# A change to a kernel

A Trainium2 kernel in Tile. Each change is traced through the code before it is run; then its result is given, and at the end why.

## The inputs

From the reference program:

~~~python
D_MODEL = 1024
BATCH = 1
SEQ = 1024
DEPTH = 1
HEAD_DIM = 64
HEADS_PER_GROUP = 8
DILATED_GROUPS = ((128, 1), (512, 4), (2048, 16))
N_GROUPS = len(DILATED_GROUPS)
N_ATTN_HEADS = N_GROUPS * HEADS_PER_GROUP
ATTN_W = N_ATTN_HEADS * HEAD_DIM
ATTN_OUT_W = HEADS_PER_GROUP * HEAD_DIM
BLOCK = 128
REL_BUCKETS = 32
REL_MAX_DISTANCE = 2048
CONV_CHANNELS = D_MODEL
CONV_WIDTH = 31
FFN_HIDDEN = -(-8 * D_MODEL // (3 * 256)) * 256
IN_W = 3 * ATTN_W + 2 * CONV_CHANNELS + 2 * D_MODEL
RMS_EPS = 1e-6
LN_EPS = 1e-5
NEG_INF = -1e30
kernel_name = "hybrid_dilated_attn_conformer_conv_gated_block"
_drawn_inputs = setup_inputs
def setup_inputs(seed: int = 0) -> dict:
    key = jax.random.key(seed)
    ks = jax.random.split(key, 20)
    f32 = jnp.float32
    def nrm(k, shape, scale):
        return jax.random.normal(k, shape, f32) * scale
    def gain(k, shape):
        return 1.0 + 0.05 * jax.random.normal(k, shape, f32)
    return {
        "x": jax.random.normal(ks[0], (BATCH, SEQ, D_MODEL), f32),
        "rel_bias_table": nrm(ks[1], (REL_BUCKETS, N_ATTN_HEADS), 0.2),
        "g_pre_mix": gain(ks[2], (DEPTH, D_MODEL)),
        "w_in": nrm(ks[3], (DEPTH, D_MODEL, IN_W), D_MODEL ** -0.5),
        "b_glu": nrm(ks[4], (DEPTH, 2 * CONV_CHANNELS), 0.02),
        "w_dw": nrm(ks[5], (DEPTH, CONV_WIDTH, CONV_CHANNELS), CONV_WIDTH ** -0.5),
        "b_dw": nrm(ks[6], (DEPTH, CONV_CHANNELS), 0.02),
        "g_conv_ln": gain(ks[7], (DEPTH, CONV_CHANNELS)),
        "b_conv_ln": nrm(ks[8], (DEPTH, CONV_CHANNELS), 0.02),
        "w_conv_out": nrm(ks[9], (DEPTH, CONV_CHANNELS, D_MODEL), CONV_CHANNELS ** -0.5),
        "b_conv_out": nrm(ks[10], (DEPTH, D_MODEL), 0.02),
        "w_attn_out": nrm(ks[11], (DEPTH, ATTN_OUT_W, D_MODEL), ATTN_OUT_W ** -0.5),
        "w_mix_out": nrm(ks[12], (DEPTH, D_MODEL, D_MODEL), D_MODEL ** -0.5),
        "g_post_mix": gain(ks[13], (DEPTH, D_MODEL)),
        "g_pre_ffn": gain(ks[14], (DEPTH, D_MODEL)),
        "w_ffn_in": nrm(ks[15], (DEPTH, D_MODEL, 2 * FFN_HIDDEN), D_MODEL ** -0.5),
        "w_ffn_out": nrm(ks[16], (DEPTH, FFN_HIDDEN, D_MODEL), FFN_HIDDEN ** -0.5),
        "g_post_ffn": gain(ks[17], (DEPTH, D_MODEL)),
    }
def setup_inputs(seed=0):
    import zlib
    import numpy as np
    out = dict(_drawn_inputs(seed))
    spreads = {}
    factors = {'b_glu': 3.046, 'b_conv_ln': 3.637}
    for name, (base, spread) in spreads.items():
        noise = np.random.default_rng([zlib.crc32(name.encode()), seed]).standard_normal(out[name].shape)
        drawn = base * np.exp(spread * noise) if base else spread * noise
        out[name] = __import__('jax').numpy.asarray(drawn.astype(out[name].dtype))
    for name, factor in factors.items():
        out[name] = (out[name] * factor).astype(out[name].dtype)
    return out
~~~

## The kernel

This version passes the check below. Parts that the changes do not touch are left out, as marked.

~~~python
from contextlib import ExitStack
from collections import deque
import math
import concourse.bass as bass
import concourse.tile as tile
from concourse import mybir
from concourse._compat import with_exitstack
F32 = mybir.dt.float32
F32R = mybir.dt.float32r
AF = mybir.ActivationFunctionType
OP = mybir.AluOpType
AX = mybir.AxisListType
T = 1024
D = 1024
KT = 8
H = 512
FF = 2816
FT = FF // 128
TAPS = 31
# ... lines 20 to 35 left out
C_PRE, C_BU, C_BG, C_DW, C_BDW = 0, 8, 16, 24, 24 + 8 * TAPS
# ... lines 37 to 41 left out
class Build:
    def __init__(self, ctx, tc, aps):
        self.tc, self.nc = tc, tc.nc
        self.__dict__.update(aps)
        self.small = ctx.enter_context(tc.tile_pool(name="small", bufs=1))
# ... lines 47 to 55 left out
    def slot(self, dt=F32, shape=None):
# ... lines 57 to 61 left out
    def half(self, dt=F32):
        self.uid += 1
        return self.pool.tile([128, 512], dt, tag="c", bufs=NHALF, name=f"c{self.uid}")
# ... lines 65 to 72 left out
    def bank(self, tag="g"):
        self.uid += 1
        return self.psum.tile([128, 512], F32, tag=tag, bufs=self.tags[tag], name=f"p{self.uid}")
    def tiny(self, n, tag, bufs):
        self.uid += 1
        return self.small.tile([128, n], F32, tag=tag, bufs=bufs, name=f"{tag}{self.uid}")
# ... lines 79 to 83 left out
    def later(self, n, step):
        self.plan.setdefault(self.ticks + n, []).append(step)
    def tick(self):
        self.ticks += 1
        for step in self.plan.pop(self.ticks, ()):
# ... lines 89 to 91 left out
        for e in list(self.gens):
# ... lines 93 to 95 left out
            try:
                e[1] = next(e[0]) or 0
# ... lines 98 to 100 left out
    def beat(self):
        if self.fine is None:
            return
        self.credit += self.RATE
        while self.credit >= 1 and self.fine is not None:
            self.credit -= 1
            if next(self.fine, self) is self:
                self.fine = None
    T, sums = None, None
    def first_sums(self, e):
        while self.T is None:
            next(e[0])
        self.sums = e
    def finish(self, e):
        if e in self.gens:
            for _ in e[0]:
# ... lines 117 to 131 left out
    def part(self, i, c):
        nc = self.nc
        if self.jobs[i][2] in ("values", "second"):
# ... lines 135 to 204 left out
    def weights(self, i):
        J = self.jobs
        def after(j):
            j += 1
            while j + 1 < len(J) and J[j + 1][2] in ("second", "row2"):
                j += 1
            return j
        j = after(i - 1) if i == 0 or J[i][2] not in ("second", "row2") else i
# ... lines 213 to 217 left out
        return self.hl.pop(i)
    def timed(self, now, then, load, split):
# ... lines 220 to 224 left out
        return [self.hl.pop(i) for i in now]
# ... lines 226 to 243 left out
    def unit(self, w, rhs, nk):
        nc = self.nc
        ps = self.bank()
        hi, lo = w
        for kt in range(nk):
# ... lines 249 to 253 left out
            for _ in range(3):
# ... lines 255 to 260 left out
        for kt in range(4):
# ... lines 262 to 267 left out
    def winograd(self, W, T, f11, f12, f21, f22):
        nc = self.nc
        X, Z = self.bank(), self.bank()
        x1, x2, v1 = self.half(), self.half(), self.half()
# ... lines 272 to 278 left out
        V = self.bank()
# ... lines 280 to 294 left out
        V = x2 = None
# ... lines 296 to 299 left out
    def quarter_sums(self, B, blocks):
        nc = self.nc
        T = {n: [] for n in ("T1", "T2", "T3", "T4")}
        T["B11"], T["B21"], T["B22"] = blocks
        def keep(name, x):
            x = self.split(x, H)
            T[name].append((x[:, :H], x[:, H:]))
        for i in range(4):
            b11, b12, b22 = B[0][i], B[1][i], B[1][i + 4]
            t1 = self.half()
            nc.vector.tensor_tensor(t1, b11, b12, op=OP.subtract)
            nc.vector.scalar_tensor_tensor(b11, t1, -1.0, b22, op0=OP.mult, op1=OP.subtract)
            keep("T1", t1)
            yield 1
            keep("T2", b11)
            yield 3
        self.T = T
        for i in range(4):
            b11, b12, b21, b22 = B[0][i], B[1][i], B[0][i + 4], B[1][i + 4]
            self.wsplit.tensor_tensor(b22, b22, b12, op=OP.subtract)
            nc.vector.scalar_tensor_tensor(b21, b11, -1.0, b21, op0=OP.mult, op1=OP.subtract)
            yield 0
            keep("T3", b22)
            yield 1
            keep("T4", b21)
            yield 0
    def rstd(self, acc, n, eps_col, gap=3):
        nc = self.nc
        nt = n // 128
        ps = self.bank("s")
        for t in range(nt):
            nc.tensor.matmul(ps[:, t:t + 1], acc[:, t * 128:(t + 1) * 128], self.mean_col,
                             start=True, stop=True)
        st = self.tiny(8, "st", 2)
        rs = self.tiny(8, "rs", 2)
        nc.scalar.activation(st[:, :nt], ps[:, :nt], AF.Sqrt, bias=eps_col)
        nc.vector.reciprocal(rs[:, :nt], st[:, :nt])
        nc.vector.tensor_tensor(st[:, :nt], rs[:, :nt], rs[:, :nt], op=OP.mult)
        nc.vector.scalar_tensor_tensor(st[:, :nt], ps[:, :nt], eps_col, st[:, :nt], op0=OP.add, op1=OP.mult)
        nc.vector.tensor_scalar(st[:, :nt], st[:, :nt], -0.5, 1.5, op0=OP.mult, op1=OP.add)
        nc.vector.tensor_tensor(rs[:, :nt], rs[:, :nt], st[:, :nt], op=OP.mult)
        yield gap
        out = []
        for b in range(0, nt, 4):
            pb = self.bank("s")
            for t in range(b, min(nt, b + 4)):
                nc.tensor.transpose(pb[:, (t - b) * 128:(t - b + 1) * 128],
                                    rs[:, t:t + 1].to_broadcast([128, 128]), self.ident)
            out.append(pb)
        return out
# ... lines 350 to 356 stand in the diff
        nc.vector.memset(self.eps_rms, RMS_EPS)
        self.eps_ln = self.small.tile([128, 1], F32, name="eps_ln")
        nc.vector.memset(self.eps_ln, LN_EPS)
        warm = self.tiny(1, "warm", 1)
        nc.scalar.activation(warm, self.eps_ln, AF.Square)
    def col(self, c):
        return self.par[:, c:c + 1]
    def bias_lines(self):
        nc = self.nc
        self.rep = []
        def load(g):
            oh = self.slot()
            nc.sync.dma_start(oh[0:33, :384], self.p_onehot[g])
            return oh
        nxt = load(0)
        tab = self.half()
        nc.gpsimd.memset(tab[32:33, :24], 1.0)
        nc.gpsimd.dma_start(tab[0:32, :24], self.p_tab)
        yield 10
        for g in range(3):
            oh, nxt = nxt, load(g + 1) if g < 2 else None
            ps = self.bank()
            nc.tensor.matmul(ps[0:8, :384], tab[0:33, g * 8:(g + 1) * 8], oh[0:33, :384],
                             start=True, stop=True)
            yield 1
            nc.scalar.copy(oh[64:72, :384], ps[0:8, :384])
            line = self.dram.tile([8, 384], F32, name=f"line{g}")
            nc.sync.dma_start(line, oh[64:72, :384])
            rep = self.dram.tile([8, 128, 384], F32, name=f"rep{g}")
            yield 10
            nc.sync.dma_start(rep, bass.AP(tensor=line.tensor, offset=line.offset,
                                           ap=[[384, 8], [0, 128], [1, 384]]))
            self.rep.append(rep)
            yield 14
    def bias_tile(self, g, hp):
        nc = self.nc
        bt = self.half()
        rep = self.rep[g]
        base = rep.offset + 2 * hp * 128 * 384
        nc.sync.dma_start(bt.rearrange("p (h c) -> p h c", h=2),
# ... lines 397 to 402 stand in the diff
        xs = [self.slot() for _ in range(KT)]
        for i in jobs:
# ... lines 405 to 415 stand in the diff
        nc.sync.dma_start(xs[1], self.xT[1])
        for x, d in w:
            nc.sync.dma_start(x[:, 256:], d[:, 256:])
# ... lines 419 to 426 stand in the diff
        def weight_parts(i, kt):
            s = slice(kt * 128, (kt + 2) * 128)
            wh, wl = W[i]
            nc.scalar.copy(wh[:, s], self.raw[jobs[i]][:, s])
            nc.vector.tensor_tensor(wl[:, s], self.raw[jobs[i]][:, s], f(wh[:, s]), op=OP.subtract)
        def square(kt):
            q = self.slot()
            nc.scalar.activation(q, xs[kt], AF.Square)
# ... lines 435 to 447 stand in the diff
                        weight_parts(i, kt)
            if kt:
                acc = square(kt - 1)
            self.hH.append(hi)
            self.hL.append(lo)
        acc = square(KT - 1)
        for i in jobs:
            del self.raw[i]
        self.load_ahead(jobs[-1] + 2)
        self.queue_split(jobs[-1] + 2)
        norm = self.rstd(acc, T, self.eps_rms)
        pb = None
        for kt in range(KT):
            s = slice(kt * 128, (kt + 1) * 128)
            for i in range(n):
                for a, b in ((W[i][0], self.hH), (W[i][0], self.hL), (W[i][1], self.hH)):
                    for hf in range(2):
# ... lines 465 to 473 stand in the diff
                except StopIteration as e:
                    pb = e.value
        self.rs = self.slot()
        for hf in range(2):
            nc.scalar.copy(self.rs[:, hf * H:(hf + 1) * H], pb[hf])
        self.xs = xs
        return banks
    def renorm(self):
        nc = self.nc
        nh, nl = [], []
        for kt in range(KT + 1):
            if kt < KT:
                nh.append(self.slot(F32R))
                x = self.xs[kt]
                nc.vector.scalar_tensor_tensor(x, x, self.gains[:, kt:kt + 1], self.rs, op0=OP.mult, op1=OP.mult)
                nc.scalar.copy(nh[kt], x)
                yield 1
            if kt:
                nl.append(self.slot(F32R))
                nc.vector.tensor_tensor(nl[-1], self.xs[kt - 1], f(nh[kt - 1]), op=OP.subtract)
                yield 2
        self.new = nh, nl
    def h_rhs(self, hf):
        s = slice(hf * H, (hf + 1) * H)
        return lambda kt: (self.hH[kt][:, s], self.hL[kt][:, s])
    def gate_out(self, j, sg, hf, ps, raw):
        nc = self.nc
        s = sg[:, hf * H:(hf + 1) * H]
        if raw:
            nc.vector.tensor_tensor(s, ps, self.rs[:, hf * H:(hf + 1) * H], op=OP.mult)
            ps = s
        nc.scalar.activation(s, ps, AF.Sigmoid, bias=self.col(C_BG + j))
    def glu_out(self, j, sg, hf, ps, raw):
        nc = self.nc
        s = sg[:, hf * H:(hf + 1) * H]
        if raw:
            t = self.half()
            nc.vector.tensor_tensor(t, ps, self.rs[:, hf * H:(hf + 1) * H], op=OP.mult)
            ps = t
        nc.vector.scalar_tensor_tensor(s, ps, self.col(C_BU + j), s, op0=OP.add, op1=OP.mult)
    def gate(self, j, job, raw=False):
        w = self.weights(job)
        sg = self.slot()
        for hf in range(2):
            self.gate_out(j, sg, hf, self.unit(w, self.h_rhs(hf), KT), raw)
        return sg
    def glu(self, j, job, sg, raw=False):
        w = self.weights(job)
        for hf in range(2):
            self.glu_out(j, sg, hf, self.unit(w, self.h_rhs(hf), KT), raw)
# ... lines 524 to 526 left out
    def conv_consts(self):
        nc = self.nc
        self.nbu = self.small.tile([128, 8], F32, name="nbu")
        nc.vector.tensor_scalar(self.nbu, self.par[:, C_BU:C_BU + 8], -1.0, None, op0=OP.mult)
        w = self.par[:, C_DW:C_DW + 8 * TAPS].rearrange("p (b i) -> p b i", b=8)
# ... lines 532 to 534 left out
        nc.vector.tensor_scalar(self.bias2, self.par[:, C_BDW:C_BDW + 8], 2.0, None, op0=OP.mult)
    def conv(self):
# ... lines 537 to 543 left out
        def phases(u):
            x = u.rearrange("p (m e) -> p e m", e=2)
            s = self.half()
            nc.gpsimd.tensor_tensor(s, x[:, 0], x[:, 1], op=OP.add)
            return x[:, 0], x[:, 1], s
        nxt, src = fetch(0), None
        yield 0
        for b in range(8):
            while self.un <= b:
                yield 0
            if nxt is None:
                nxt = fetch(b)
                yield 12
            src = src or phases(nxt)
            s, nxt, ahead = src[2], None, None
            A = [self.bank("cv") for _ in range(3)]
            for j in range(16):
                if j == 8 and b < 7 and self.un > b + 1:
                    nxt = fetch(b + 1)
                if j == 14 and nxt is not None:
                    ahead = phases(nxt)
                w = (self.lag(b, 2 * j), self.lag(b, 2 * j + 1) if j < 15 else None,
                     self.pairs[:, b, j:j + 1] if j < 15 else self.lag(b, 30))
                for i in range(3):
                    if w[i] is None:
                        continue
                    if j == 0 and i == 1:
                        nc.vector.tensor_scalar(A[i], src[i], w[i], None, op0=OP.mult)
                    elif j == 0:
                        nc.vector.tensor_scalar(A[i], src[i], w[i], self.col(C_BDW + b) if i == 0 else
                                                self.bias2[:, b:b + 1], op0=OP.mult, op1=OP.add)
                    else:
                        nc.vector.scalar_tensor_tensor(A[i][:, j:], src[i][:, :H - j], w[i], A[i][:, j:],
                                                       op0=OP.mult, op1=OP.add)
# ... lines 578 to 587 left out
            self.later(8, lambda b=b, o=o: nc.sync.dma_start(self.d_conv[b], o))
            if self.csum is None:
# ... lines 590 to 605 left out
    def hold(self, step):
        self.later(self.HOLD, step)
    def glu_pair(self, j, job):
# ... lines 609 to 619 left out
        def f12(z, x):
            nc.vector.tensor_tensor(x, z, x, op=OP.add)
            def rest():
                sigmoid(x)
                nc.vector.scalar_tensor_tensor(x, s[1], -1.0, x, op0=OP.mult, op1=OP.mult)
# ... lines 625 to 627 left out
        def f21(x):
            u = self.half()
            nc.scalar.activation(u, x, AF.Identity, scale=-1.0, bias=self.col(C_BU + j))
            nc.vector.tensor_tensor(u, u, s[0], op=OP.mult)
# ... lines 632 to 634 left out
    def gate_pair(self, dst, job):
# ... lines 636 to 650 left out
        def f21(x):
            o = self.half()
# ... lines 653 to 655 left out
    def qk_pair(self, g, hp, job):
# ... lines 657 to 670 left out
        def parts(y, hf, dst, scale):
            h = self.half(F32R)
            if scale is None:
                nc.scalar.copy(h, y)
                nc.vector.tensor_tensor(y.bitcast(F32R), y, f(h), op=OP.subtract)
            else:
                nc.scalar.activation(h, y, AF.Copy, scale=scale)
                nc.vector.scalar_tensor_tensor(y.bitcast(F32R), y, scale, f(h), op0=OP.mult, op1=OP.subtract)
# ... lines 679 to 682 left out
        def row1(hf):
            def g(z, x):
                y = self.half()
# ... lines 686 to 688 left out
        def f22(x, v):
            y = self.half()
            nc.vector.tensor_tensor(perm(y), nat(x), nat(v), op=OP.add)
            return lambda: parts(y, 1, dq, 0.125)
        def f21(x):
            h, l = self.half(F32R), self.half(F32R)
            nc.scalar.activation(perm(h), nat(x), AF.Copy, scale=0.125)
            nc.vector.scalar_tensor_tensor(perm(l), nat(x), 0.125, perm(f(h)), op0=OP.mult, op1=OP.subtract)
# ... lines 697 to 701 left out
    def stacks(self, g, hp):
        st = self.tiny(96, "stat", 3).rearrange("p (g u e) -> p g u e", g=3, u=8)
        return [g, hp, [[None] * 3, [None] * 3], None, st, 0]
# ... lines 705 to 723 left out
    def double(self, p, hf):
        s, top, low = slice(hf * H, (hf + 1) * H), slice(0, 64), slice(64, 128)
        for k, a, b in p[2]:
            self.nc.gpsimd.tensor_copy(a[low, s], f(a[top, s]))
            self.nc.gpsimd.tensor_copy(b[top, s], f(b[low, s]))
# ... lines 729 to 752 left out
    def v(self, g, hg, now, then):
        nc = self.nc
        W = [x for w in self.timed(now, then, 4, 16) for x in w]
        def out(i, x):
            for e in range(2):
                if g == 0:
                    nc.sync.dma_start(self.d_v[g, 2 * hg + e][:, (i - 3) * 128:(i + 1) * 128], x[:, e * H:(e + 1) * H])
                    continue
                nc.sync.dma_start(self.d_v[g, 2 * hg + e].rearrange("(t p) c -> p t c", p=128)[:, i - 3:i + 1],
                                  x.rearrange("p (t e c) -> p t e c", t=4, e=2)[:, :, e])
            if i == 7:
                self.later(8, lambda: setattr(self, "vn", self.vn + 1))
        for i in range(8):
            ps = self.bank("g" if self.normed > 8 else "gto"[i % 3])
            t = slice(i * 128, (i + 1) * 128)
            for kt in range(KT):
                w = W[kt // 2][:, kt % 2 * H:(kt % 2 + 1) * H]
                a, b = self.hH[kt][:, t], self.hL[kt][:, t]
                nc.tensor.matmul(ps, a, w, start=kt == 0, stop=kt == KT - 1, skip_group_check=True)
                nc.tensor.matmul(ps[:, 256:], b, w[:, :256], start=False, stop=kt == KT - 1, skip_group_check=True)
                if kt % 2:
                    for _ in range(6):
                        self.beat()
                w = None
                if kt % 2:
                    if i == 7:
                        W[kt // 2] = None
                    self.tick()
            nc.scalar.copy(self.vsum[:, i % 2 * H:(i % 2 + 1) * H], ps)
            if i % 2 == 0:
                continue
            if i % 4 == 1:
                x = self.ring()
            y = self.vsum.rearrange("p (t k n) -> p k t n", t=2, k=2)
            d = x[:, i % 4 // 2 * H:(i % 4 // 2 + 1) * H].rearrange("p (t n) -> p t n", t=2)
            if g == 0:
                y = y.rearrange("p k t (e c) -> p k e t c", e=2)
                d = x.rearrange("p (e t c) -> p e t c", e=2, t=4)[:, :, i % 4 - 1:i % 4 + 1]
            nc.gpsimd.tensor_tensor(d, y[:, 0], y[:, 1], op=OP.add)
            if i % 4 == 3:
                self.later(5, lambda i=i, x=x: out(i, x))
                x = None
    LT, LP = 4, 5
    added = None
    normed = 0
    def attention(self):
        live, s, total = {}, 0, 96
        order = [(g, 2 * hg + i) for hg in range(2) for g in range(3) for i in range(2)]
# ... lines 801 to 807 stand in the diff
            if s < total:
                if x is None and nxt and there():
                    x = self.values(*nxt[:2])
                if u == 8:
# ... lines 812 to 820 stand in the diff
                    cur, u, nxt, V = nxt, 0, None, []
                    self.ending = s == total - 8
                live[s] = a = {}
                self.att_s(a, cur, V, u)
                u += 1
                if u in (4, 5):
                    if len(V) < 2:
                        V.append(self.value_parts(x, u - 4))
                    if u == 5:
                        x = None
                if u == 6 and cur[0] == 2:
                    self.other_stats(cur)
                if u in (6, 7) and nxt:
                    self.double(nxt, u - 6)
                if u == 8:
                    cur[2] = cur[3] = V = None
                if u == 1:
                    if second:
                        nxt, second = second, None
                    elif order:
                        nxt = self.stacks(*order.pop(0))
                if nxt and nxt[5] < 5:
                    self.stack_load(nxt)
            if 0 <= s - 1 < total:
                self.att_e(live[s - 1])
            yield 0
            done, self.added = self.added, None
            if done:
                next(done)
            if 0 <= s - self.LT < total:
                self.att_t(live, s - self.LT)
                yield 0
            for _ in done or ():
                pass
            done = None
            if 0 <= s - self.LP < total:
                yield from self.att_p(live, s - self.LP)
            s += 1
        for _ in self.added:
            pass
        self.added = None
    def att_s(self, a, p, V, u):
        nc = self.nc
        g, hp, ops, bt, st = p[:5]
        if g == 0:
            blocks = [u - 1, u] if u else [u]
# ... lines 867 to 872 left out
        ps = self.bank("s")
# ... lines 874 to 877 left out
        sp = self.half()
# ... lines 879 to 883 left out
    def att_e(self, a):
# ... lines 885 to 887 left out
        for hh in range(2):
            nc.scalar.activation(sp[:, hh * 256:hh * 256 + n], sp[:, hh * 256:hh * 256 + n], AF.Exp, scale=-1.0,
# ... lines 890 to 899 left out
    def att_t(self, live, k):
# ... lines 901 to 905 left out
        ps = self.bank("t")
        for j, (x, i) in enumerate(items):
            c = hh * 256 + i * 128
            nc.tensor.transpose(ps[:, j * 128:(j + 1) * 128], x["sp"][:, c:c + 128], self.ident)
# ... lines 910 to 914 left out
        hi, lo = self.half(F32R), self.half(F32R)
# ... lines 916 to 918 left out
    def att_p(self, live, k):
# ... lines 920 to 922 left out
        if hh == 0:
            a["o"] = self.bank("o")
        ps = a["o"]
        hi, lo = a.pop(("pt", hh))
# ... lines 927 to 933 left out
                kb = self.place(g, kb)
                v = a["V"][kb // 4]
                c = (kb % 4) * 256 + hh * 128
                o = ps[0:cols, hh * 256 + q:hh * 256 + q + n]
                nc.tensor.matmul(o, v[:, c:c + cols], z[:, x:x + n], start=e == 0 and j == 0,
                                 stop=e == 1 and j == len(todo) - 1, skip_group_check=True)
                if j == 0:
                    yield 0
        hi = lo = v = z = None
        if hh == 0:
            return
        del live[k - 1], live[k]
        self.added = self.att_o(a, ps)
    def att_o(self, a, ps):
        nc = self.nc
        low = self.half()
        nc.scalar.copy(low[0:64], ps[64:128])
        yield
        g, hp, u = a["g"], a["hp"], a["u"]
        if u == 0:
            self.O = self.ring()
        O = self.O
        e = (8, 2, 128)[g]
        if g == 0:
            d = O.rearrange("p (c m) -> p m c", c=8)[:, u * 16:u * 16 + 32]
        elif g == 1:
            d = O.rearrange("p (e c m) -> p c m e", e=2, c=4)[:, u // 2]
        else:
            d = O[:, u * 128:u * 128 + 256].rearrange("p (c m) -> p c m", c=2)
        for h in range(2):
            x, y = (z[0:64, h * 256:(h + 1) * 256].rearrange("p (a e) -> p a e", e=e) for z in (ps, low))
            nc.vector.tensor_tensor(d[h * 64:(h + 1) * 64], x, y, op=OP.add)
        a["o"] = None
        if u == 6:
            kept = g == 2 and hp > 1
            if not kept:
                self.later(6, lambda x=self.O: nc.sync.dma_start(self.d_att[g, hp], x))
            if g == 2:
                self.merges.append(self.bg(self.merge(hp, a["p"][4], self.O if kept else None)))
            self.O = None
    def spread(self, hp, g):
        x, d = self.slot(), self.d_w[hp]
        for e in range(2):
            self.nc.sync.dma_start(x[e * 64:(e + 1) * 64], bass.AP(
                tensor=d.tensor, offset=d.offset + (2 * g + e) * T, ap=[[0, 64], [1, T]]))
        return x
# ... lines 980 to 997 stand in the diff
        yield 8 if hp > 2 else 3
        ps = self.bank("t")
        nc.tensor.transpose(ps[0:48, :128], t[:, 80:], self.ident)
        nc.scalar.copy(t[0:48], ps[0:48, :128])
        ps = None
        self.weighed += 1
        yield 1
        (nc.gpsimd if hp > 1 else nc.sync).dma_start(self.d_w[hp].rearrange("f (u p) -> (f u) p", u=8), t[0:48])
        t = None
        yield 4
        while not self.ending or hp > self.turn:
            yield 0
        def load(g):
            y = self.slot()
            nc.sync.dma_start(y, self.d_att[g, hp])
            return y
        y = load(0)
        yield 1
        x = self.spread(hp, 0)
        yield 1
        z = load(1)
        yield 1
        w = self.spread(hp, 1)
        yield 7
        self.turn += hp == 0
        while self.fine is not None or hp > self.done:
            yield 0
        nc.vector.tensor_tensor(y, y, x, op=OP.mult)
        x = None
        x = self.spread(hp, 2)
        yield 1
        nc.vector.tensor_tensor(z, z, w, op=OP.mult)
        w = None
        w = load(2) if last is None else last
        last = None
        yield 1
        nc.vector.tensor_tensor(y, y, z, op=OP.add)
        z = None
        self.turn += hp > 0
        yield 9
        self.done += 1
        nc.vector.tensor_tensor(w, w, x, op=OP.mult)
        x = None
        yield 2
        z = self.slot()
        nc.vector.tensor_tensor(z.rearrange("p (m c) -> p c m", c=8), *(a.rearrange("p (c m) -> p c m", c=8) for a in (y, w)),
# ... lines 1044 to 1056 left out
        return lambda kt: (ops[kt][:, :512], ops[kt][:, 512:])
    def conv_norm(self):
        nc = self.nc
        mean = self.slot()
        A = []
        def load():
            A.append(self.slot())
            nc.sync.dma_start(A[-1], self.d_conv[len(A) - 1])
        for _ in range(4):
            load()
        yield 3
        for hf in range(2):
            s = slice(hf * H, (hf + 1) * H)
            ps = self.bank("s")
            nc.tensor.matmul(ps, self.mean_col.to_broadcast([128, 128]), self.csum[:, s], start=True, stop=True)
            nc.scalar.copy(mean[:, s], ps)
        self.csum = None
        yield 1
        q = []
        for b in range(10):
            if b < 4:
                load()
            if b < 8:
                nc.vector.tensor_tensor(A[b], A[b], mean, op=OP.subtract)
            if 0 < b < 9:
                q.append(self.slot())
                nc.scalar.activation(q[-1], A[b - 1], AF.Square)
            if b > 2:
                p = q.pop(0)
                nc.vector.tensor_tensor(q[0], q[0], p, op=OP.add)
            p = None
            yield 3 - b % 2
        mean = None
        yield 3
        pb = yield from self.rstd(q[0], T, self.eps_ln, 6)
        rs = self.slot()
        for hf in range(2):
            nc.scalar.copy(rs[:, hf * H:(hf + 1) * H], pb[hf])
        q = None
        for b in range(9):
            if b < 8:
                nc.vector.tensor_tensor(A[b], A[b], rs, op=OP.mult)
            if b:
                a, A[b - 1] = A[b - 1], None
                nc.scalar.activation(a, a, AF.Silu, bias=self.col(C_BLN + b - 1), scale=self.col(C_GLN + b - 1))
                self.later(4, lambda b=b, a=a: nc.sync.dma_start(self.d_act[b - 1], a))
# ... lines 1103 to 1108 stand in the diff
    def conv_split(self):
        self.cop = [[], []]
        nc = self.nc
        def load():
            x = self.slot()
            for e in range(2):
                hf, b = divmod(self.cn + e, 8)
                nc.sync.dma_start(x[:, e * H:(e + 1) * H], self.d_act[b][:, hf * H:(hf + 1) * H])
            self.cn += 2
            return x
        self.cn = 0
        x = [load(), load()]
        yield 16
        for i in range(16):
            while i > 3 and not self.room:
                yield 0
            self.cop[i // 8].append(self.split(x[0][:, i % 2 * H:(i % 2 + 1) * H], H))
            if i % 2:
                x.pop(0)
            while self.cn < 16 and len(x) < (3 if self.room else 2):
                x.append(load())
            yield 2 if i < 4 else 1 + i % 2
    def rstd_rows(self, m, e):
        nc = self.nc
        v = self.tiny(4, "rr", 4)
        a, r, t = v[:, 0:1], v[:, 1:2], v[:, 2:3]
        nc.scalar.activation(t, m, AF.Sqrt, bias=e)
        nc.vector.tensor_tensor(a, m, e, op=OP.add)
        nc.vector.reciprocal(r, t)
        nc.vector.scalar_tensor_tensor(t, r, r, a, op0=OP.mult, op1=OP.mult)
        nc.vector.tensor_scalar(t, t, -0.5, 1.5, op0=OP.mult, op1=OP.add)
        nc.vector.tensor_tensor(r, r, t, op=OP.mult)
        return r
    def residual(self, banks, x, gain, out, gap=0):
        nc = self.nc
        ss = self.tiny(4, "ss", 4)
        for nh in range(2):
            nc.scalar.activation(out[:, nh * H:(nh + 1) * H], banks[nh], AF.Square, scale=ROOT, accum_out=ss[:, nh:nh + 1])
        yield gap
        nc.vector.tensor_scalar(ss[:, 2:3], ss[:, 0:1], RMS_EPS, None, op0=OP.add)
        r = self.rstd_rows(ss[:, 1:2], ss[:, 2:3])
        yield gap
        for nh in range(2):
            s = slice(nh * H, (nh + 1) * H)
            nc.vector.scalar_tensor_tensor(out[:, s], banks[nh], r, gain[:, s], op0=OP.mult, op1=OP.mult)
            yield gap
# ... lines 1155 to 1158 left out
    def mix_norm(self, tt, banks, x):
# ... lines 1160 to 1165 left out
        ss = self.tiny(4, "ss", 4)
# ... lines 1167 to 1170 left out
        if tt % 4 == 3:
            yield 8
            op, y = [], None
            for kt in range(8):
                ps = self.bank("s")
                for i in range(4):
                    nc.tensor.transpose(ps[:, i * 128:(i + 1) * 128], self.hn[tt // 4][i][:, kt * 128:(kt + 1) * 128], self.ident)
                if y is not None:
# ... lines 1179 to 1192 left out
def build(ctx, tc, aps):
    B = Build(ctx, tc, aps)
# ... lines 1195 to 1211 left out
    vj = {(g, hg): (job(aps["w_v"][2 * g + hg, 0], kind="values"), job(aps["w_v"][2 * g + hg, 1], kind="second"))
# ... lines 1213 to 1219 left out
    B.d_conv = [B.dram.tile([128, 1024], F32, name=f"dconv{b}") for b in range(8)]
    B.d_ga = [B.dram.tile([128, 1024], F32, name=f"dga{b}") for b in range(8)]
    B.d_act = [B.dram.tile([128, 1024], F32, name=f"dact{b}") for b in range(8)]
    B.d_u = [B.dram.tile([128, 1024], F32, name=f"du{b}") for b in range(8)]
    B.d_qk = {(g, hp): [B.dram.tile([256, 1024], F32, name=f"d{n}{g}{hp}") for n in "kq"]
              for g in range(3) for hp in range(4)}
    B.d_gc = [B.dram.tile([128, 1024], F32, name=f"dgc{b}") for b in range(8)]
    B.d_x2 = [B.dram.tile([128, 1024], F32, name=f"dx2{t}") for t in range(8)]
    B.d_q = {n: [B.dram.tile([128, H], F32, name=f"dq{n}_{p}") for p in range(FT // 2)]
             for n in ("A11", "A12", "A22", "S1", "S2", "S3", "S4")}
    B.d_att = {(g, hp): B.dram.tile([128, T], F32, name=f"datt{g}{hp}") for g in range(3) for hp in range(4)}
    B.d_v = {(g, hp): B.dram.tile([T, 128] if g else [128, T], F32, name=f"dv{g}{hp}") for g in range(3) for hp in range(4)}
    B.d_w = [B.dram.tile([6, T], F32, name=f"dw{p}") for p in range(4)]
    B.d_st = {(g, hp): B.dram.tile([T, 4], F32, name=f"dst{g}{hp}") for g in range(2) for hp in range(4)}
    def u_out(j, x):
        nc.sync.dma_start(B.d_u[j], x)
        B.un = j + 1
    B.vn, B.un = 0, 0
    j0 = (glu_jobs[0][0], glu_jobs[0][1], glu_jobs[1][0])
    B.banks(g=6, s=2)
    banks = B.start(j0)
    sgs = [B.slot(), B.slot()]
    for hf in range(2):
        B.gate_out(0, sgs[0], hf, banks[0][hf], True)
    for hf in range(2):
        B.glu_out(0, sgs[0], hf, banks[1][hf], True)
    u_out(0, sgs[0])
    for hf in range(2):
        B.gate_out(1, sgs[1], hf, banks[2][hf], True)
    banks = None
    B.banks(g=5, cv=3)
# ... lines 1251 to 1256 left out
    B.hH, B.hL = B.new
    xs = [[x[:, hf * H:(hf + 1) * H] for x in B.xs] for hf in range(2)]
    B.new = B.xs = B.rs = None
    h = [[(x[:, hf * H:(hf + 1) * H], y[:, hf * H:(hf + 1) * H]) for x, y in zip(B.hH, B.hL)] for hf in range(2)]
    qs = B.bg(B.quarter_sums(xs, (h[0][:4], h[0][4:], h[1][4:])))
    h = xs = None
    B.conv_consts()
    conv = B.conv()
    next(conv)
    for j in range(3, FIRST):
        u_out(j, B.glu(j, glu_jobs[j][1], B.gate(j, glu_jobs[j][0])))
    def plain_gate(n, job, early):
        w = B.weights(job) if early else B.timed([job], co[:1], 3, 9)[0]
        for hf in range(2):
            if hf and n == 7 - EARLY:
                B.later(2, lambda: setattr(B, "room", True))
            ps = B.unit(w, B.h_rhs(hf), KT)
            if early:
                s = B.half()
                nc.scalar.copy(s, ps)
                B.half_out(B.d_gc[n], hf, s)
            else:
                s = B.slot() if hf == 0 else s
                nc.scalar.copy(s[:, hf * H:(hf + 1) * H], ps)
        if not early:
            B.later(4, lambda: nc.sync.dma_start(B.d_gc[n], s))
    for n in range(EARLY):
        plain_gate(8 - EARLY + n, early[n], True)
    B.first_sums(qs)
    def beside():
        B.wsplit = nc.gpsimd
        B.conv_sums = True
        B.bg(conv)
    B.summed = beside
    B.PIECE = 4
    for j in range(FIRST, 8):
        B.glu_pair(j, glu_pairs[j - FIRST])
    for n in range(4):
        B.gate_pair(B.d_ga[2 * n:2 * n + 2], ga[n])
    for n in range(len(gc)):
        B.gate_pair(B.d_gc[2 * n:2 * n + 2], gc[n])
    B.CONV = (1, 1, 1, 0, 1)
    for g in range(3):
        for hp in range(4):
            B.qk_pair(g, hp, qkj[g, hp])
    B.T = None
    B.wsplit = nc.vector
    B.PIECE = 4
    for _ in conv:
        pass
    B.gens = [e for e in B.gens if e[0] is not conv]
    B.conv_sums = False
    while B.to_sum:
        B.channel_sum()
    assert bl not in B.gens
    B.banks(g=2, s=2, t=2, o=2)
    B.bank("s")
    B.OT, B.merges = {}, []
    cn = B.bg(B.conv_norm())
# ... lines 1316 to 1325 stand in the diff
            cs = []
            B.later(16, lambda: cs.append(B.bg(B.conv_split())))
    B.vsum = None
    B.RATE = RU
    B.PIECE = 3
    for n in range(LATE):
        plain_gate(8 - LATE - EARLY + n, late[n], False)
    B.hH = B.hL = None
    def conv_rhs(hf):
        def at(kt):
            while len(B.cop[hf]) <= kt:
                next(cs[0][0])
            x = B.cop[hf][kt]
            return x[:, :H], x[:, H:]
        return at
    mg = {}
    def gate_load(d, late=0):
        c = B.slot()
        if late:
            B.later(late, lambda: nc.sync.dma_start(c, d))
        else:
            nc.sync.dma_start(c, d)
        return c
    nxt = gate_load(B.d_gc[0], 1)
    ws = {}
    for n, hf in [(n, hf) for hf in range(2) for n in range(3)] + [(n, hf) for n in range(3, 8) for hf in range(2)]:
        if hf == 0:
            ws[n] = B.weights(co[n])
            mg[n] = nxt
            nxt = gate_load(B.d_gc[n + 1]) if n < 7 else (gate_load(B.d_ga[0]), gate_load(B.d_gc[0]))
        if B.tags["g"] == 2 and B.weighed == 4:
            B.banks(g=6, s=2)
        ps = B.unit(ws[n], conv_rhs(hf), KT)
        c = mg[n].rearrange("p (m e) -> p e m", e=2)[:, hf]
        if n >= 8 - LATE - EARLY:
            nc.scalar.activation(c, c, AF.Sigmoid)
        nc.vector.scalar_tensor_tensor(c, ps, B.col(C_BCO + n), c, op0=OP.add, op1=OP.mult)
        if hf:
            B.later(9, lambda n=n: nc.sync.dma_start(B.d_gc[n], mg.pop(n)))
            c = None
            del ws[n]
    B.finish(cs[0])
    B.cop = None
    assert B.fine is None
    for e in B.merges:
        B.finish(e)
    if B.tags["g"] == 2:
        B.banks(g=6, s=2)
    mop = [[None] * 8, [None] * 8]
    rest = lambda: None
    B.PIECE = 1
    B.wsplit = nc.gpsimd
    for n in range(8):
        B.ahead = int(n >= 5)
        w = B.weights(ao[n])
        (c, y), nxt = nxt, (gate_load(B.d_ga[n + 1]), gate_load(B.d_gc[n + 1])) if n < 7 else None
        for hf in range(2):
            s = slice(hf * H, (hf + 1) * H)
            ps = B.unit(w, lambda kt: tuple(x[:, s] for x in B.OT[kt]), 4)
            nc.vector.tensor_tensor(c[:, s], ps, c[:, s], op=OP.mult)
# ... lines 1386 to 1393 left out
    B.OT = None
    W = [B.weights(mx[0])]
    B.g_mix = B.row_gain(aps["g_mix_row"])
    B.hn, B.h2, B.h2f = [[], []], [None, None], [[], []]
    norms = []
    def load_x(tt):
        x = (B.half(), B.half())
# ... lines 1401 to 1403 left out
    B.PIECE = 2
    xt = {0: load_x(0), 1: load_x(1)}
    for tiles in ((0, 1), (2,), (3,), (4,), (5,), (6,), (7,)):
        banks = {tt: (B.bank(), B.bank()) for tt in tiles}
        for kt in range(KT):
            if len(W) == kt:
                B.ahead = int(kt < KT - 1)
                W.append(B.weights(mx[kt]))
            for tt in tiles:
                m = mop[tt // 4]
                o = (tt % 4) * 128
                for st, wt, a, b in ((m[kt][:, o:o + 128], W[kt][0], 1, 0), (m[kt][:, o:o + 128], W[kt][1], 0, 0),
                                     (m[kt][:, H + o:H + o + 128], W[kt][0], 0, 1)):
                    for nh in range(2):
                        nc.tensor.matmul(banks[tt][nh], st, wt[:, nh * H:(nh + 1) * H], start=bool(kt == 0 and a),
                                         stop=bool(kt == KT - 1 and b))
# ... lines 1420 to 1423 left out
        B.PIECE = 3
        B.ahead = 0
        m = None
        for tt in tiles:
# ... lines 1428 to 1433 left out
            norms.append(B.bg(B.mix_norm(tt, banks[tt], xt.pop(tt))))
    for e in norms[:-1]:
        B.finish(e)
    B.PIECE = 4
    held = {}
    def spill(p, name, x):
        nc.sync.dma_start(B.d_q[name][p], x)
    def sums(p, a11, a12, a21, a22):
        sub = nc.vector.tensor_tensor
        if a12 is None and a22 is None:
            s3 = B.half()
# ... lines 1445 to 1447 left out
        elif a12 is None:
# ... lines 1449 to 1453 left out
        else:
            spill(p, "A12", a12)
            s4 = B.half()
            sub(s4, a12, a11, op=OP.subtract)
            spill(p, "S4", s4)
    def ffn_half(j, hf, W):
        o = B.half()
        ps = B.unit(W[0], B.rhs(B.h2[hf]), KT)
        nc.scalar.activation(o, ps, AF.Silu)
        ps = B.unit(W[1], B.rhs(B.h2[hf]), KT)
        nc.vector.tensor_tensor(o, ps, o, op=OP.mult)
        held[j, hf] = o
    B.wsplit = nc.vector
# ... lines 1467 to 1471 left out
    B.g_mix = None
# ... lines 1473 to 1478 left out
    B.summed = lambda: None
    B.first_sums(qs)
    B.h2 = B.h2f = None
    for j in range(0, PLAIN, 2):
        def plain_sums(n, p=j // 2, q=[held.pop((j + e, hf)) for e in range(2) for hf in range(2)]):
# ... lines 1484 to 1491 left out
        for n in range(3):
            B.later(6 + 5 * n + j, lambda n=n, f=plain_sums: f(n))
# ... lines 1494 to 1503 left out
    def a_load(k):
        if k < 7 * NP:
            x = B.half()
# ... lines 1507 to 1509 left out
    def loads(k):
# ... lines 1511 to 1513 left out
        while extra and (22 - len(extra)) * 30 <= 22 * (k - LEAD + 1):
            w_load(*extra.pop(0))
# ... lines 1516 to 1519 left out
    def splits(k):
# ... lines 1521 to 1536 left out
        elif name == "B22":
            x = Wo.pop((p, 0))
            sub(x[:, R], Wo.pop((p, 1))[:, R], x[:, R], op=OP.subtract)
# ... lines 1540 to 1550 left out
    for j in range(PLAIN, FT):
# ... lines 1552 to 1560 left out
        def f12(z, x):
            nc.vector.tensor_tensor(x, z, x, op=OP.add)
            def rest():
                nc.scalar.activation(x, x, AF.Silu)
                nc.vector.scalar_tensor_tensor(x, s[1], -1.0, x, op0=OP.mult, op1=OP.mult)
# ... lines 1566 to 1570 left out
        def f21(x):
            nc.vector.scalar_tensor_tensor(s[0], x, -1.0, s[0], op0=OP.mult, op1=OP.mult)
# ... lines 1573 to 1585 left out
    B.T = None
    gain = B.row_gain(aps["g_ffn_row"])
    B.banks(y=4, x=4)
    B.bank("y")
    C = [[B.slot() for _ in range(4)], []]
    SS = [[B.tiny(4, "so", 8) for _ in range(4)] for _ in range(2)]
    def square(h, t, c, src):
        q = B.half()
        nc.scalar.activation(q, src, AF.Square, scale=ROOT, accum_out=SS[h][t][:, c:c + 1])
    def out_norm(h, t, last, gap):
# ... lines 1596 to 1600 left out
        nc.vector.tensor_tensor(o[:, s], src, gain[:, s], op=OP.mult)
# ... lines 1602 to 1604 left out
        for s in (L, R):
            nc.vector.scalar_tensor_tensor(o[:, s], o[:, s], r, x2[:, s], op0=OP.mult, op1=OP.add)
# ... lines 1607 to 1616 left out
    def left0():
        for t in range(4):
# ... lines 1619 to 1623 left out
            nc.vector.tensor_tensor(o, o, gain[:, L], op=OP.mult)
            yield 2
    def right1():
        for t in range(4):
            c = C[1][t][:, R]
            square(1, t, 1, c)
            nc.vector.tensor_tensor(c, c, gain[:, R], op=OP.mult)
# ... lines 1631 to 1638 left out
    X, Y = [B.bank("x") for _ in range(4)], None
    for i in range(7):
        if i == 1 or i == 3:
            Y = [B.bank("y") for _ in range(4)]
# ... lines 1643 to 1665 left out
        elif i == 3:
            C[1] = [B.slot() for _ in range(4)]
# ... lines 1668 to 1698 left out
def kernel(**inputs):
# ... lines 1700 to 1714 left out
    par = np.concatenate([pc(g["g_pre_mix"][0]), pc(bg[:1024]), pc(bg[1024:]), dw, pc(g["b_dw"][0]),
                          pc(g["g_conv_ln"][0]), pc(g["b_conv_ln"][0]), pc(g["b_conv_out"][0]),
                          pc(g["g_post_mix"][0]), pc(g["g_pre_ffn"][0]), pc(g["g_post_ffn"][0])], axis=1)
    assert par.shape == (128, NPAR)
# ... lines 1719 to 1727 left out
    arrays = {
        "xT": A(g["x"][0].T).reshape(8, 128, 1024),
# ... lines 1730 to 1739 left out
        "p_par": A(par),
        "p_tab": A(g["rel_bias_table"]),
        "p_onehot": onehot,
        "p_ident": np.eye(128, dtype=np.float32),
# ... lines 1744 to 1752 left out
~~~

## The check

Each version is built for the chip and then run in the instruction-level simulator with its race detector on. The run must end, and the outputs must be finite and agree with the reference within bounds. A version can fail by a data race, a semaphore race, a deadlock, NaN or inf, wrong values, a read of memory that it has not written, or a refusal by the build. The simulator fills memory that was never written with NaN and refuses most reads of bytes that still belong to an earlier tile. Tile gives a tile its slot at its first write; tiles of one tag take their slots in the order in which the code first writes them, while other ready work may be reordered; a deadlock over slots is found when the kernel is built.

## Change 1, to the kernel above

~~~diff
--- before.py
+++ after.py
@@ -350,7 +350,6 @@
     def consts(self):
         nc = self.nc
         self.ident = self.small.tile([128, 128], F32, name="ident")
-        nc.gpsimd.dma_start(self.ident, self.p_ident)
         self.mean_col = self.small.tile([128, 1], F32, name="mean_col")
         nc.vector.memset(self.mean_col, 1.0 / D)
         self.eps_rms = self.small.tile([128, 1], F32, name="eps_rms")
@@ -397,6 +396,14 @@
                           bass.AP(tensor=rep.tensor, offset=base + 127,
                                   ap=[[383, 128], [128 * 384, 2], [1, 256]]))
         return bt
+    def idle_products(self):
+        nc = self.nc
+        z = self.half()
+        nc.vector.memset(z[:, :256], 0.0)
+        z = z[:, :256].bitcast(mybir.dt.bfloat16)
+        ps = self.bank("s")
+        for _ in range(9):
+            nc.tensor.matmul(ps, z[:, :128], z, start=True, stop=True)
     def start(self, jobs):
         nc = self.nc
         n = len(jobs)
@@ -405,11 +412,12 @@
             self.raw[i] = self.slot()
         self.sent = self.queued = jobs[-1] + 1
         self.gains = self.small.tile([128, 8], F32, name="gains")
-        nc.scalar.dma_start(self.gains, self.p_par[:, C_PRE:C_PRE + 8])
+        nc.sync.dma_start(self.gains, self.p_par[:, C_PRE:C_PRE + 8])
         w = [(self.raw[i], self.jobs[i][0]) for i in jobs]
+        nc.scalar.dma_start(xs[0][:, :H], self.xT[0][:, :H])
         nc.sync.dma_start(w[0][0][:, :256], w[0][1][:, :256])
-        nc.sync.dma_start(xs[0][:, :H], self.xT[0][:, :H])
-        nc.scalar.dma_start(xs[0][:, H:], self.xT[0][:, H:])
+        self.idle_products()
+        nc.sync.dma_start(xs[0][:, H:], self.xT[0][:, H:])
         self.consts()
         for x, d in w[1:]:
             nc.sync.dma_start(x[:, :256], d[:, :256])
@@ -419,8 +427,9 @@
         w = x = None
         for kt in range(2, KT):
             nc.sync.dma_start(xs[kt], self.xT[kt])
+        nc.sync.dma_start(self.ident, self.p_ident)
         self.par = self.small.tile([128, NPAR], F32, name="par")
-        nc.gpsimd.dma_start(self.par, self.p_par)
+        nc.sync.dma_start(self.par, self.p_par)
         banks = [[self.bank() for _ in range(2)] for _ in range(n)]
         W = [(self.slot(F32R), self.slot(F32R)) for _ in range(n)]
         self.hH, self.hL, acc = [], [], None
@@ -435,13 +444,14 @@
             if acc is not None:
                 nc.vector.tensor_tensor(q, q, acc, op=OP.add)
             return q
-        weight_parts(0, 0)
         for kt in range(KT):
             hi, lo = self.slot(F32R), self.slot(F32R)
             for s in (slice(0, H), slice(H, T)) if kt == 0 else (slice(0, T),):
                 nc.scalar.activation(hi[:, s], xs[kt][:, s], AF.Copy, scale=self.gains[:, kt:kt + 1])
                 nc.vector.scalar_tensor_tensor(lo[:, s], xs[kt][:, s], self.gains[:, kt:kt + 1], f(hi[:, s]),
                                                op0=OP.mult, op1=OP.subtract)
+                if kt == 0 and s.start == 0:
+                    weight_parts(0, 0)
             if kt % 2 == 0:
                 for i in range(n):
                     if kt or i:
@@ -465,9 +475,9 @@
                         nc.tensor.matmul(banks[i][hf], a[:, s], b[kt][:, hf * H:(hf + 1) * H],
                                          start=kt == 0 and a is W[i][0] and b is self.hH,
                                          stop=kt == KT - 1 and a is W[i][1])
+                if kt == KT - 2 and i == 0:
+                    next(norm)
                 self.tick()
-            if kt == KT - 3:
-                next(norm)
             if kt == KT - 2:
                 try:
                     next(norm)
@@ -801,7 +811,9 @@
         nxt, cur, u, x, V = self.stacks(*order.pop(0)), None, 8, None, None
         for i in range(5):
             self.stack_load(nxt)
-        second, doubled = self.stacks(*order.pop(0)), 0
+        for hf in range(2):
+            self.later(22 + 5 * hf, lambda p=nxt, hf=hf: self.double(p, hf))
+        second = self.stacks(*order.pop(0))
         def there():
             return nxt[1] // 2 * 3 + nxt[0] < self.vn
         while s < total + self.LP:
@@ -812,9 +824,6 @@
                     while self.normed < 9 or x is None:
                         if second and second[5] < min(5, self.normed - 6):
                             self.stack_load(second)
-                        if cur is None and doubled < min(2, self.normed - 5):
-                            self.double(nxt, doubled)
-                            doubled += 1
                         if x is None and there():
                             x = self.values(*nxt[:2])
                         yield 0
@@ -980,18 +989,22 @@
     def merge(self, hp, st, last):
         nc = self.nc
         yield 2
-        t = self.tiny(128, "mrg", 1)
+        t = self.tiny(128, "mrg", 2)
         m, r = (t[:, i * 16:(i + 1) * 16].rearrange("p (u e) -> p u e", u=8) for i in range(2))
         w = t[:, 32:80].rearrange("p (g u e) -> p g u e", g=3, u=8)
         low, tot = st[:, :, :, 0:2], st[:, :, :, 2:4]
         nc.vector.tensor_reduce(m, low.rearrange("p g u e -> p u e g"), AX.X, OP.min)
+        yield 1
         nc.vector.tensor_tensor(w, low, m.unsqueeze(1).to_broadcast([128, 3, 8, 2]), op=OP.subtract)
         nc.scalar.activation(t[:, 32:80], t[:, 32:80], AF.Exp, scale=-1.0)
         yield 2
-        nc.vector.tensor_tensor(tot, tot, w, op=OP.mult)
+        nc.gpsimd.tensor_tensor(tot, tot, w, op=OP.mult)
+        yield 1
         nc.vector.tensor_reduce(m, tot.rearrange("p g u e -> p u e g"), AX.X, OP.add)
+        yield 1
         nc.vector.reciprocal(r, m)
-        nc.vector.tensor_tensor(t[:, 80:].rearrange("p (g e u) -> p g u e", g=3, e=2).rearrange("p g u e -> p g u e"), w,
+        yield 1
+        nc.gpsimd.tensor_tensor(t[:, 80:].rearrange("p (g e u) -> p g u e", g=3, e=2).rearrange("p g u e -> p g u e"), w,
                                 r.unsqueeze(1).to_broadcast([128, 3, 8, 2]), op=OP.mult)
         yield 1
         m = r = w = low = tot = None
@@ -1103,6 +1116,8 @@
                 a = None
                 self.normed = b
             yield 1
+        nc.scalar.activation(rs[:, :1], self.eps_ln, AF.Exp)
+        rs = None
         yield 11
         self.normed = 9
     room = False
@@ -1316,10 +1331,10 @@
     att = B.attention()
     B.vsum = B.slot()
     vs = list(vj.values()) + [late[:1] or co[:1]]
+    B.later(20, lambda: next(att))
     for i, (g, hg) in enumerate(vj):
         B.v(g, hg, vs[i], vs[i + 1])
         if i == 0:
-            next(att)
             B.fine = att
         elif i == 4:
             assert cn not in B.gens
~~~

### Trace

1. The hunks in order.
 - `consts`: the gpsimd load of `ident` goes.
 - `idle_products`: new. One half (tag "c"), one PSUM bank of tag "s", nine bf16 matmuls.
 - `start`, loads: `gains`, `xs[0]` halves, `ident` and `par` change queue or place.
 - `start`, split: `weight_parts(0, 0)` moves after the first half of `hi`/`lo` at kt 0.
 - `start`, norm: the first `next(norm)` moves from kt 5 to kt 6, i 0.
 - `attention`: the two `double` calls on the first stack become `later(22)` and `later(27)`; `doubled` goes.
 - `merge`: "mrg" bufs 1 to 2, four more yields, two products move to gpsimd.
 - `conv_norm`: an Exp activation writes `rs[:, :1]`.
 - `build`: `next(att)` moves from the end of the first `v` to tick 20.

2. `ident`. Is it read before its new write? The write is now `nc.sync.dma_start(self.ident, self.p_ident)` after the `xs[2..7]` loads. The text from `self.consts()` to there holds only DMAs and memsets, and the warm activation reads `eps_ln`. The first reader is the transpose in the second part of `rstd`, far later in code, so the tracked dependency orders it. `par` keeps its position; only its queue changes. Both are plain same-dtype copies, legal from sync. Closed.

3. `idle_products`. `z = self.half()` is [128, 512] fp32; `memset(z[:, :256], 0.0)` writes 1024 bytes per partition. The bitcast gives 512 bf16 columns, exactly those 1024 bytes. `z[:, :128]` is stationary, `z` moving with N = 512, output [128, 512] fp32 = 2048 bytes, one bank. Every byte read is written. Both operands have one dtype, and the output is fp32 PSUM, so no low-precision accumulation arises.
 Does tag "s" exist? `B.banks(g=6, s=2)` stands directly before `B.start(j0)`. Use of "s": idle takes the first buffer, `rstd`'s `ps` the second, the first `pb` the idle one (no reader left), the second `pb` the one of `ps`, whose last reader is the `scalar_tensor_tensor` before the yield. No cycle. Nothing reads the idle bank, and all nine writers are on one engine; the Trainium skill's PSUM page says matmuls start and complete in program order.

4. Loads of `xs[0]` and `raw`. `xs[0][:, :H]` now goes first on scalar, `w[0]` columns 0 to 255 next on sync, `xs[0][:, H:]` after. All bytes of `xs[0]` still get written once. First-write order in the slot tag changes by one swap, early in the kernel with 11 slots named. No load waits for another tile's release there. Closed.

5. Moved `weight_parts(0, 0)`. At kt 0, `s` is slice(0, 512): `s.start == 0`, so it runs once. The second pass has start 512; for kt ≥ 1 `kt == 0` fails. The later loop `if kt or i` skips exactly (0, 0). `weight_parts` has its own `s`, so the outer `s` is intact. Its source, columns 0 to 255 of `raw`, was loaded in step 4. The matmuls come later in code. Closed.

6. `norm`. First `next` at kt = 6, i = 0, inside the i loop; it runs to `yield gap`. After the loop at kt = 6 the old `next(norm)` ends the generator and StopIteration carries `out`. One start and one end, so `pb` has two banks. The inserted column matmuls go to an "s" bank, while open groups lie in "g" banks, so no `first_mm` of the former clears bits of the latter. Closed.

7. First stack. Does `double` come before its first use? Let t0 be the tick count at the `v` loop. `next(att)` runs at t0+20; `v` ticks 8 × 4 = 32 times, so this falls inside the first `v`, with `self.fine` still None: no re-entry. The five `stack_load` calls precede `later`, so `p[2]` has been through the same five loads that preceded `double` before. Doubles run at t0+42 and t0+47.
 `att_s` needs `normed` = 9. The yields of `conv_norm` sum to 3 + 1 + 25 + 3 + 6 + 9 + 11 = 58, and each generator advances at most once a tick; so `normed = 9` comes at about t0+58 or later. 47 < 58: both halves are doubled before `att_s` emits. The lambda binds `p=nxt`, and `p[2]` is cleared only at u = 8. Closed.

8. Does the first `next(att)` otherwise behave at tick 20? `there()` is 0 < 0, false; `second[5] < min(5, -6)` is false; it reaches `yield 0`. The d_qk data of (0, 0) were produced by the first `qk_pair`, eleven pairs earlier. Closed.

9. Slots. The first stack's tiles are now taken 12 ticks earlier, while `conv_norm` holds `mean`, up to 8 of `A` and up to 3 of `q`: 12, plus apparently six for the stack, about 18. The slot count and the body of `stack_load` are left out, so whether they fit is not decided by printed lines. This remains a risk of deadlock, not a finding.

10. `merge`. `gpsimd.tensor_tensor(tot, tot, w)`: both are SBUF views of `st` and `t`, no PSUM operand, in place at identical addresses. The second product writes columns 80 to 127 of `t` and reads 32 to 79 and `r` in 16 to 31: no overlap. Patterns have at most three free dims. Cross-engine order (ACT Exp, Pool, DVE reduce, reciprocal, Pool, PE transpose) is by tracked tiles.
 Do the longer yields let a "stat" slot be reused under `st`? The last `st` access is 10 ticks after the start instead of 6. With 3 buffers, the slot is wanted by the stack three places on, first written about 12 s-steps after the merge starts; each step yields several times, so at six beats a tick this is over 10 ticks unless RATE is above about 0.8, and it is left out. Even then tracked dependencies would need the later write emitted first. "mrg" with two buffers covers the longer life of `t`; it costs 512 bytes. The space total cannot be formed.

11. Exp in `conv_norm`. It overwrites `rs[:, :1]` after the b loop; the last reader of `rs` is the multiply at b = 7, earlier in code, so write-after-read is tracked. `A` is unaffected. exp(1e-5) is finite. `normed` and `yield 11` keep their counts. Closed.

12. `weighed` rises eight ticks later. The switch `B.weighed == 4` is tested at each unit, and the fallback after `B.finish` covers the rest; the transposes into "t" precede `weighed += 1`, so no "t" bank is asked for after the switch. Closed.

13. Weighing. No printed line breaks ordering, shapes or values. The riskiest new access is the earlier stack load with deferred `double`, whose order is closed by 47 < 58; the remaining doubt is slot space around tick 20 and 512 bytes in the small pool. The forecast is a pass, with deadlock as the chief alternative.

Verdict before the run: it passes the check (chance of passing: 72 in 100).

### Result

The version passed the check. It also gave the right result on a Trainium2 chip.

## Why change 1 passed

A near version deadlocked:

~~~text
DeadlockException: Deadlock detected!
Tile mrg1220_7395 (needed by I-7396, InstTensorReduce from kernel.py::996) is waiting for a slot of tag 'mrg' of pool 'small' (bufs=1); all of that tag's slots are held by mrg1152_7087.
If the tiles on a line above must be live at the same time, raise bufs= for their tag or give some of them another tag.
  line 1762, in kernel: with tile.TileContext(nc) as tc:
~~~

From that version to this one:

~~~diff
--- before.py
+++ after.py
@@ -990,5 +990,5 @@
         nc = self.nc
         yield 2
-        t = self.tiny(128, "mrg", 1)
+        t = self.tiny(128, "mrg", 2)
         m, r = (t[:, i * 16:(i + 1) * 16].rearrange("p (u e) -> p u e", u=8) for i in range(2))
         w = t[:, 32:80].rearrange("p (g u e) -> p g u e", g=3, u=8)
@@ -1117,4 +1117,6 @@
                 self.normed = b
             yield 1
+        nc.scalar.activation(rs[:, :1], self.eps_ln, AF.Exp)
+        rs = None
         yield 11
         self.normed = 9
@@ -1330,8 +1332,8 @@
     B.vsum = B.slot()
     vs = list(vj.values()) + [late[:1] or co[:1]]
+    B.later(20, lambda: next(att))
     for i, (g, hg) in enumerate(vj):
         B.v(g, hg, vs[i], vs[i + 1])
         if i == 0:
-            next(att)
             B.fine = att
         elif i == 4:
~~~

The place most exposed is the scratch tile of `merge`. Counted by the sum of the values it yields, it is held from its first write, `nc.vector.tensor_reduce(m, ...)`, to `t = None`. The kernel before the change has 2 + 1 + 3 + 1 = 7 (12 for hp 3). The four added `yield 1` make it 11 (16).

`order` puts (2, 0) directly before (2, 1), and (2, 2) directly before (2, 3), so two merges start about eight attention steps apart. The next pair lies five stacks, 40 steps, behind. At most two tiles should therefore be live, and `t = self.tiny(128, "mrg", 2)` gives each a slot.

The near version has the same longer merge with `self.tiny(128, "mrg", 1)`. Its message says so: `mrg1220_7395`, needed by a TensorReduce, waits for the only slot, held by `mrg1152_7087`. Likely these are two neighbouring merges, the second's first reduce being emitted while the first still has work to emit; the message does not name the hp values. With one buffer the kernel before the change was presumably protected by its shorter hold. The other two differences from the near version, the Exp in `conv_norm` and the place of `next(att)`, touch neither this tag nor the yields of `merge`.

The rule comes from the message: tiles of a tag that must be live together need that many `bufs`.

The trace in hindsight. The forecast was right. Step 10 decided it, but only by the clause "covers the longer life of `t`": it never summed 7 against 11, nor set that beside the spacing of two merges. Step 13 names the earlier stack load as riskiest, while the near version failed at "mrg".

Recounts agree: yields in `conv_norm` that sum to 58, doubles at t0+42 and t0+47, four added yields, 512 bytes per "mrg" buffer.

Step 9 rested on left-out lines (slot count, `stack_load`) and guessed the number of stack tiles; step 10's 12 steps were an estimate, and RATE, as it says itself, is left out. The result settles both doubts of step 13: the slots around tick 20 and the extra 512 bytes fit.

To carry over. When yields are added inside a background generator that holds a tile, recount the hold from first write to release and compare it with the spacing of the next instance; if two instances must then be live at the same time, the tag needs a buffer for each, or one of them another tag.
